# A change to a kernel

A Trainium2 kernel in raw Bass. Each change is traced through the code before it is run; then its result is given, and at the end why.

## The inputs

From the reference program:

~~~python
D_MODEL = 1024
BATCH = 1
SEQ = 256
DEPTH = 1
HEAD_DIM = 64
MIX_WIDTH = D_MODEL
ATT_HEADS = 8
GDN_HEADS = 8
ATT_WIDTH = ATT_HEADS * HEAD_DIM
GDN_WIDTH = GDN_HEADS * HEAD_DIM
MOBA_BLOCK = 256
MOBA_TOPK = 3
MOBA_QCHUNK = 32
GDN_CHUNK = 64
CONV_WIDTH = 4
D_FF = 4 * D_MODEL
REL_BUCKETS = 32
REL_MAX_EXACT = 16
REL_MAX_DIST = 128
EPS = 1e-6
IN_SIZES = [ATT_WIDTH, ATT_WIDTH, ATT_WIDTH, 3 * GDN_WIDTH, GDN_WIDTH, GDN_HEADS, GDN_HEADS]
IN_COLS = sum(IN_SIZES)
CONV_WIDTH_2 = D_MODEL
CONV_K = 3
RET_HEADS = 4
RET_QK_DIM = D_MODEL // RET_HEADS
RET_V_DIM = 2 * RET_QK_DIM
RET_QK = RET_HEADS * RET_QK_DIM
RET_V = RET_HEADS * RET_V_DIM
CHUNK = 128
ROPE_BASE = 10000.0
D_FF_2 = -(-8 * D_MODEL // (3 * 256)) * 256
IN_SIZES_2 = (CONV_WIDTH_2, CONV_WIDTH_2, CONV_WIDTH_2, RET_QK, RET_QK, RET_V, RET_V, D_MODEL, D_MODEL)
N_IN = sum(IN_SIZES_2)
_drawn_inputs = setup_inputs
def setup_inputs(seed=0):
    out = dict(first_inputs(seed))
    for name, value in second_inputs(seed + 1).items():
        if name != "x":
            out[name + "_2"] = value
    return out
def setup_inputs(seed=0):
    import zlib
    import numpy as np
    out = dict(_drawn_inputs(seed))
    spreads = {}
    factors = {'g_ret_2': 6.306, 'g_ffn_2': 3.732}
    for name, (base, spread) in spreads.items():
        noise = np.random.default_rng([zlib.crc32(name.encode()), seed]).standard_normal(out[name].shape)
        drawn = base * np.exp(spread * noise) if base else spread * noise
        out[name] = __import__('jax').numpy.asarray(drawn.astype(out[name].dtype))
    for name, factor in factors.items():
        out[name] = (out[name] * factor).astype(out[name].dtype)
    return out
~~~

## The kernel

This version passes the check below. Parts that the changes do not touch are left out, as marked.

~~~python
import math
from contextlib import ExitStack
import numpy as np
import concourse.bass as bass
from concourse import mybir
F32 = mybir.dt.float32
FR = mybir.dt.float32r
ALU = mybir.AluOpType
ACT = mybir.ActivationFunctionType
AXX = mybir.AxisListType.X
EPS = 1e-6
S = 256
D = 1024
RR = 3
HR = 4
AHEAD = 2
U = 2048
NEG = -1e30
def buckets():
    d = np.arange(256)
# ... lines 21 to 26 stand in the diff
    i = np.arange(128)[:, None]
    j = np.arange(128)[None, :]
    low = (i // (2 * s) == j // (2 * s)) & (i // s % 2 == 1) & (j // s % 2 == 0)
    return (low | (i == j)).astype(np.float32)
# ... lines 31 to 102 left out
PLAN = plan()
# ... lines 104 to 109 left out
NSM = _at
class Line:
    def __init__(self, sem):
        self.sem, self.at, self.strict = sem, {}, False
    def begin(self, e):
        self.e, self.n, self.met, self.arrivals = e, 0, {}, {}
    def tick(self, *names):
        self.n += 1
        for name in names:
            self.at[name] = self.n
        return 1
    def mark(self, name):
        self.at[name] = self.n
    def wait_ge(self, by, name):
        value = by.at[name] if self.strict else by.at.get(name, 1)
        if value and self.met.get(by, 0) < value:
            self.met[by] = value
            self.e.wait_ge(by.sem, value)
    def wait_dma(self, sem, value=16):
        if self.arrivals.get(sem, 0) < value:
            self.arrivals[sem] = value
            self.e.wait_ge(sem, value)
# ... lines 132 to 138 left out
def rep(a, m):
    return a.unsqueeze(1).broadcast_to([128, m, a.shape[1]])
# ... lines 141 to 144 left out
def halves(a):
    return a.rearrange("p (a s) -> p a s", a=2)
# ... lines 147 to 158 left out
def memory(nc, top):
    M = Memory()
    def sb(stack, name, shape, dt=F32):
        return stack.enter_context(nc.sbuf_tensor("t_" + name, shape, dt))
    M.banks = top.enter_context(nc.psum_tensor("banks", [128, 8, 512], F32))
    M.bank = [M.banks[:, i, :] for i in range(8)]
    M.raw = sb(top, "raw", [128, RR, U])
    M.wh = sb(top, "wh", [128, HR, U], FR)
    M.wl = sb(top, "wl", [128, HR, U], FR)
    M.hx = sb(top, "hx", [128, 8, 2, S], FR)
    M.hh, M.hl = M.hx[:, :, 0, :], M.hx[:, :, 1, :]
    M.x = sb(top, "x", [128, 2, D])
    M.xt = sb(top, "xt", [128, 2, D])
    M.ident = sb(top, "ident", [128, 128])
    M.small = sb(top, "small", [128, 256])
    st = M.st = sb(top, "st", [128, 128])
    M.half = sb(top, "half", [128, 128])
    hold = sb(top, "hold", [128, 2048])
    M.wbc = hold[:, 0:1024]
    M.rest = M.wbc.rearrange("p (i n) -> p i n", i=2)
    M.junk, M.junk2 = hold[:, 1024:1536], hold[:, 1536:2048]
    M.ms, M.mp, M.part, M.xpart = st[:, 0:2], st[:, 2:4], st[:, 4:8], st[:, 8:12]
    M.lg, M.sp = st[:, 16:24], st[:, 24:32]
    M.mv, M.rs = st[:, 40:44].rearrange("p (n w) -> p n w", w=2), st[:, 44:46]
    with ExitStack() as p1:
        cin = M.cin = sb(p1, "cin", [128, 12, S + 3])
        cout = M.cout = sb(p1, "cout", [128, 12, S])
        tm = M.tm = sb(p1, "tm", [128, 2, 1536])
        kb = M.kb = sb(p1, "kb", [128, 2, 512])
        M.dU = sb(p1, "dU", [128, 16, 128])
# ... lines 189 to 197 stand in the diff
        M.nearby = M.xt[:].rearrange("p t (s n) -> p (t s) n", n=128)
        M.XT = M.xt[:, 0, :].rearrange("p (s n) -> p s n", n=64)
        fold = tab[:, 7:10, :].rearrange("p a n -> p (a n)")
        M.levels = [fold[:, 64 * l:64 * l + 64] for l in range(len(LEVELS))]
        M.same64, M.eye64 = fold[:, 192:256], fold[:, 256:320]
        M.kT = cout1[:, 0:1024].rearrange("p (j s) -> p j s", j=4)
        M.kq = cout1[:, 1024:3072].rearrange("p (j c w n) -> p j c w n", j=4, c=2, w=2)
        M.kd = tm[:, 0, 0:512]
        M.triu, M.nstrict, M.ones, M.near, M.same, delta, M.cap = (tab[:, i, :] for i in range(7))
        M.delta = delta[:, 0:BASE]
        M.ab = M.dU[:, 0:2, :].rearrange("p a n -> p (a n)")
        M.sa, M.eb = (gs[:, i:i + 16].rearrange("p (c h) -> p c h", c=2) for i in (0, 16))
        M.sa1, M.eb1, M.sn = gs[:, 0:16], gs[:, 16:32], gs[:, 32:48]
        M.ea, M.beta, M.graw, M.gcum = gs[:, 48:56], gs[:, 56:72], gs[:, 72:88], gs[:, 88:104]
        M.eg, M.kdx, M.rn, M.so = gs[:, 104:120], gs[:, 120:136], gs[:, 136:168], gs[:, 176:192]
        M.ab_ = M.ng8[:, 0:128].rearrange("p (s i) -> p s i", i=BASE)
        M.xc = M.ng8[:, 128:256].rearrange("p (s i) -> p s i", i=BASE)
        M.pr = M.ng8[:, 256:384].rearrange("p (s i) -> p s i", i=BASE)
        M.co = M.sq[:, 1024:2048]
        M.Ug = [heads(kb[:, g, :]) for g in range(2)]
        M.zt = cout1[:, 0:1024].rearrange("p (c n) -> p c n", c=2)
        M.vn, M.S1 = tm[:, 1, 0:512], tm[:, 1, 512:768]
        M.o_all = M.sq[:, 0:1024].rearrange("p (c n) -> p c n", c=2)
        M.qs, M.r1 = M.sq[:, 1024:1536], M.sq[:, 1536:2048]
        M.osq = kb[:].rearrange("p c n -> p (c n)")
        with ExitStack() as pa:
            M.qT = sb(pa, "qT", [128, 4, S])
            M.kTa = sb(pa, "kTa", [128, 4, S])
            M.va = sb(pa, "va", [128, 2, 512])
            M.P = sb(pa, "P", [128, 2, 384])
            M.PT = sb(pa, "PT", [128, 2, 384])
            M.T = sb(pa, "T", [128, 2, 384])
# ... lines 230 to 235 left out
        M.up = sb(p2, "up", [128, 2, 512])
        M.tail = sb(p2, "tail", [128, 2, 512])
        M.rl = sb(p2, "rl", [128, 2, 512])
        M.sqb = sb(p2, "sqb", [128, 2, 512])
        M.mh = sb(p2, "mh", [128, 6, S], FR)
        M.ml = sb(p2, "ml", [128, 6, S], FR)
    with ExitStack() as p3:
        M.ya = sb(p3, "ya", [128, 2, D])
        M.Dm = sb(p3, "Dm", [128, 4, 512])
        M.vv = sb(p3, "vv", [128, 2, 512])
# ... lines 246 to 253 left out
            M.rope = sb(pc, "rope", [128, 2, S])
            M.ra = sb(pc, "ra", [128, 2, 2, 512])
            M.dist = M.ra[:, 0, :, :]
        M.gt = sb(p3, "gt", [128, 4, S])
        M.rt = sb(p3, "rt", [128, 2, 512])
        M.ry = sb(p3, "ry", [128, 4, S])
        M.rh = sb(p3, "rh", [128, 4, S], FR)
        M.rlo = sb(p3, "rlo", [128, 4, S], FR)
        M.sg = sb(p3, "sg", [128, 2, 2, 512])
        M.gh = sb(p3, "gh", [128, 8, S], FR)
        M.gl_ = sb(p3, "gl_", [128, 8, S], FR)
        M.bn = sb(p3, "bn", [128, 2, 8])
    with ExitStack() as p4:
        M.gl = sb(p4, "gl", [128, 2, 512])
        M.gsum = sb(p4, "gsum", [128, 2, 512])
        M.usum = sb(p4, "usum", [128, 2, 512])
        M.gtail = sb(p4, "gtail", [128, 2, 512])
        M.utail = sb(p4, "utail", [128, 2, 512])
        M.fh = sb(p4, "fh", [128, 4, S], FR)
        M.fl = sb(p4, "fl", [128, 4, S], FR)
    return M
def build(nc, A, out):
    with ExitStack() as top:
        M = memory(nc, top)
        PE, AC, DV, PO = (Line(top.enter_context(nc.semaphore(n + "_done"))) for n in ("pe", "act", "dve", "pool"))
# ... lines 279 to 285 stand in the diff
        bank, st, gs, tab, ident = M.bank, M.st, M.gs, M.tab, M.ident
        acc = [[0, 1], [2, 3]]
        TAPS = [("tap", a, 3) for a in range(8)]
        def par(name):
            a, w = SM[name]
            return M.small[:, a:a + w]
        def tensor(e):
            q = PE
            q.begin(e)
            free, turn, unit = [None] * 8, [0], [0]
            def take(tile, b=None):
                if b is None:
                    b = 4 + turn[0] % 4
                    turn[0] += 1
                at[tile] = b
                return b
            def opened(b):
                if free[b]:
                    q.wait_ge(*free[b])
            def drain(b, by, name):
                free[b] = (by, name)
            def next_unit():
                i = unit[0]
                unit[0] += 1
                return i
            def all_of(by, name):
                return lambda k: q.wait_ge(by, name)
            def transpose(o, i):
                q.wait_dma(LD["ident"])
                return e.transpose(o, i, ident[:])
            def b_unit(tile, arrived, by, name, kind="B", to=None, mid=None, halved=False):
                b, i = take(tile, to), next_unit()
                assert PLAN[i][0] == kind, (i, PLAN[i], tile)
                h = i % HR
                nt = 1 if kind == "Z" else 2
                q.wait_ge(*((AC, ("hi", i, 0)) if halved else (DV, ("lo", i))))
                opened(b)
                def steps(ks, ns):
                    return [(c, k, n) for k in ks for c in range(nt) for n in ns]
                if halved:
                    order = steps(range(4), (0, 1)) + steps(range(4), (2,)) + steps(range(4, 8), range(3))
                else:
                    order = [(c, k, n) for c in range(nt) for k in range(8) for n in range(3)]
                for n_, (c, k, n) in enumerate(order):
                    if halved and n_ == 8 * nt:
                        q.wait_ge(DV, ("lo", i, 0))
                    elif halved and n_ == 12 * nt:
                        q.wait_ge(DV, ("lo", i))
                    arrived(k)
                    w, a = ((0, 0), (0, 1), (1, 0))[n]
                    if halved:
                        first, last = n_ == 0, n_ == len(order) - 1
                    else:
                        first, last = k == 0 and n == 0, k == 7 and n == 2
                    m = e.matmul(bank[b][:, c * S:c * S + S],
                                 W[w][:, h, k * 128 * nt + c * 128:k * 128 * nt + c * 128 + 128],
                                 H[a][:, k, :], start=first, stop=last, skip_group_check=halved)
                    if n_ == len(order) - 1:
                        m.then_inc(q.sem, q.tick(tile, ("unit", i)))
                    if mid and n_ == 23:
                        mid()
                drain(b, by, name)
# ... lines 348 to 370 left out
                        m.then_inc(q.sem, q.tick(tile, ("unit", i)))
# ... lines 372 to 398 left out
                                m.then_inc(q.sem, q.tick((name, t), *[("unit", i)] * t))
                    if n_ in hooks:
                        hooks[n_]()
            def a_pair(name, act, arrived, ks, outs, hooks={}, ahead=0):
# ... lines 403 to 406 left out
                steps = [(0, kk, n, c) for kk in range(2) for n in range(3) for c in range(2)]
# ... lines 408 to 410 left out
                for t, n_ in order:
                    u, kk, n, c = steps[n_]
# ... lines 413 to 423 left out
                        m.then_inc(q.sem, q.tick((name, t, c), *[("unit", i0 + 1)] * (t * c)))
                    elif kk == 1 and n == 2 and c == 1:
                        m.then_inc(q.sem, q.tick(*[("unit", i0)] * t))
# ... lines 427 to 433 left out
                    drain(outs[t][0], *drains[t])
            def constants(n):
# ... lines 436 to 458 stand in the diff
                assert PLAN[i0][0] == PLAN[i0 + 1][0] == "C"
                for t in range(2):
                    bs = [take(("turn", g, t, 0), 2 * t), take(("turn", g, t, 1), 2 * t + 1),
                          take(("turn", g, t, 2)), take(("turn", g, t, 3))]
                    for p, b in enumerate(bs):
                        opened(b)
                        for k in tiles_of(p):
                            q.wait_ge((DV, AC)[p // 2], ("xn", g, t, p // 2))
                            m = transpose(bank[b][:, place(k)[1]], M.xt[:, t, k * 128:k * 128 + 128])
                        m.then_inc(q.sem, q.tick(("turn", g, t, p)))
                        drain(b, DV, ("xl", g, t, tiles_of(p)[1]))
                    bo = take(("first", g, t))
                    opened(bo)
                    for k in range(8):
                        q.wait_ge(DV, ("lo", i0 + k // 4))
                        for n, (a, w) in enumerate(((0, 0), (0, 1), (1, 0))):
                            q.wait_ge(DV, ("xl", g, t, k))
# ... lines 476 to 478 left out
                            if n == 2 and k == 3:
                                m.then_inc(q.sem, q.tick(*[("unit", i0)] * t))
# ... lines 481 to 497 stand in the diff
                q.wait_ge(AC, "ab")
# ... lines 499 to 504 stand in the diff
                    opened(b)
                    for a in range(4):
# ... lines 507 to 509 left out
                    drain(b, AC, ("sq" if w < 2 else "tm", w, c))
            def queries_and_keys():
# ... lines 512 to 520 stand in the diff
                    q.wait_ge(DV, "graw")
                    e.matmul(bank[b][:, 0:16], M.triu, M.graw, start=True, stop=True)
                    e.matmul(bank[b][:, 16:32], M.ones, M.graw, start=True, stop=True).then_inc(q.sem, q.tick("sums"))
                    drain(b, DV, "kdx0")
# ... lines 525 to 544 left out
                    m.then_inc(q.sem, q.tick(("kT", c, w)))
                    drain(b, AC, ("kT", c, w))
# ... lines 547 to 553 stand in the diff
                    r = slice(64 * w, 64 * w + 64)
                    e.matmul(bank[b][:, 0:128], M.qT[r, p, 0:128], M.kTa[r, p, 0:128], start=True, stop=True)
                for w, b in enumerate(bs):
                    r = slice(64 * w, 64 * w + 64)
                    e.matmul(bank[b][:, 128:384], M.qT[r, p, 128:256], M.kTa[r, p, :], start=True,
                             stop=True).then_inc(q.sem, q.tick(("S", 2 * p + w)))
# ... lines 560 to 581 left out
            for g in range(0, 8, 2):
                bs = [take(("KQ", g + w), None if g < 4 else g + w - 4) for w in range(2)]
# ... lines 584 to 634 left out
                    m.then_inc(q.sem, q.tick(("U", l, g)))
# ... lines 636 to 694 left out
            def after_state():
# ... lines 696 to 713 left out
                for which in range(2):
                    bs = [take(("onto", which, w)) for w in range(2)]
# ... lines 716 to 830 left out
            for h in range(4):
# ... lines 832 to 836 left out
                bs = [take(("rv", h, n), None if h else n) for n in range(2)]
# ... lines 838 to 888 left out
                    m.then_inc(q.sem, q.tick(("turn", "ffn", t, p)))
                    drain(b, DV, ("xl", "ffn", t, tiles_of(p)[1]))
# ... lines 891 to 922 left out
                        m.then_inc(q.sem, q.tick((tile, 0), ("unit", i)))
# ... lines 924 to 939 left out
        def scalar(e):
            q = AC
            q.begin(e)
            done, unit = [0], [0]
            def hi(upto):
                while done[0] < min(upto + 1, len(PLAN)):
# ... lines 946 to 949 left out
                    q.wait_dma(raw_in[r], 16 * (i // RR + 1))
                    if i >= HR:
                        q.wait_ge(PE, ("unit", i - HR))
                    e.copy(M.wh[:, h, 0:n], M.raw[:, r, 0:n]).then_inc(q.sem, q.tick(("hi", i)))
# ... lines 954 to 969 stand in the diff
            q.at["junk"] = 0
            def norm_x(g, t):
                norm_half(g, t, 0)
                norm_half(g, t, 1)
            def norm_half(g, t, c):
                q.wait_ge(DV, ("add", g, t, c))
                square_of(M.x[:, t, cols(c)], M.xpart[:, 2 * t + c:2 * t + c + 1], ("xsq", g, t, c))
            def scale_x(g, t):
# ... lines 978 to 990 stand in the diff
                if k % 4 >= 2:
                    q.wait_ge(DV, ("xl", g, t, k - 2))
                e.activation(M.hh[:, k, t * 128:t * 128 + 128], bank[at["turn", g, t, p]][:, c], ACT.Copy,
                             scale=w[:, k:k + 1]).then_inc(q.sem, q.tick(("xh", g, t, k)))
            def between(g, w, taken, dst):
                def squares(t, c):
                    q.wait_ge(PE, (("mix" if g == "mlp" else "mlp"), t, c))
                    if (t, c) == (1, 1):
                        q.wait_ge(DV, ("m", g, t, c))
                    square_of(bank[2 * t + c][:], M.part[:, 2 * t + c:2 * t + c + 1], ("psq", g, t, c))
# ... lines 1001 to 1013 left out
                for t in range(2):
                    q.wait_ge(PE, ("first", g, t))
                    e.copy(dst[:, t, :], bank[at["first", g, t]][:]).then_inc(q.sem, q.tick(taken(t)))
# ... lines 1017 to 1034 stand in the diff
                o = M.cout[:, 2 * u:2 * u + 2, :]
                e.activation(o, o, ACT.Silu).then_inc(q.sem, q.tick(("silu", u)))
            def token_major(w):
                for c in range(2):
                    b = at["tm", w, c]
                    q.wait_ge(PE, ("tm", w, c))
                    e.copy(M.tm[:, c, w * 512:w * 512 + 512], bank[b][:]).then_inc(q.sem, q.tick(("tm", w, c)))
# ... lines 1042 to 1047 left out
            for u in range(6):
# ... lines 1049 to 1052 left out
                elif u == 0:
                    q.wait_ge(DV, "sn0")
                    e.activation(M.sn, M.sn, ACT.Exp).then_inc(q.sem, q.tick("sn1"))
                    q.wait_ge(DV, "eb")
                    e.activation(M.eb1, M.eb1, ACT.Exp, scale=-1.0).then_inc(q.sem, q.tick("eb1"))
                    q.wait_dma(LD["small"])
# ... lines 1059 to 1084 stand in the diff
                e.activation((M.qT, M.kTa)[u // 2][:, 2 * (u % 2):2 * (u % 2) + 2, :], halves(bank[at["qk", u]][:]),
                             ACT.Copy, scale=(0.125, 1.0)[u // 2]).then_inc(q.sem, q.tick(("qk", u)))
            next_unit()
            token_major(2)
# ... lines 1089 to 1095 stand in the diff
            for c in range(2):
                for w, dst in enumerate((M.kT[:, :, c * 128:c * 128 + 128], M.kq[:, :, c, 0, :], M.kq[:, :, c, 1, :])):
                    q.wait_ge(PE, ("kT", c, w))
                    e.copy(dst, quarters(bank[at["kT", c, w]][:])).then_inc(q.sem, q.tick(("kT", c, w)))
# ... lines 1100 to 1114 left out
            def att_out(p):
                q.wait_ge(PE, ("PV", p))
                q.wait_ge(PE, "w_in read")
                e.copy(M.hh[:, p, :], bank[3][:, 0:256]).then_inc(q.sem, q.tick(("oh", p)))
            for i in range(2):
                q.wait_ge(PE, ("co", i))
                e.copy(M.co[:, i * 512:i * 512 + 512], bank[i][:]).then_inc(q.sem, q.tick(("co", i)))
            next_unit()
            att_exp(0)
# ... lines 1124 to 1130 stand in the diff
            for g in range(2):
                q.wait_ge(PE, ("Xt", g))
                e.copy(M.X[:, 8 * g:8 * g + 8, :], heads(bank[at["Xt", g]][:])).then_inc(q.sem, q.tick(("X", 0, g)))
# ... lines 1134 to 1170 left out
            def gated_norm(c, name):
                q.wait_ge(DV, name)
                e.activation(M.osq[:, c * 512:c * 512 + 512], M.o_all[:, c, :], ACT.Square,
                             scale=0.125).then_inc(q.sem, q.tick(("osq", c)))
# ... lines 1175 to 1355 left out
        def vector(e):
            q = DV
            q.begin(e)
            done, unit = [0], [0]
            def lo(upto):
                while done[0] < min(upto + 1, len(PLAN)):
# ... lines 1362 to 1365 left out
                    q.wait_dma(raw_in[r], 16 * (i // RR + 1))
                    q.wait_ge(AC, ("hi", i))
                    e.tensor_tensor(M.wl[:, h, 0:n], M.raw[:, r, 0:n], M.wh[:, h, 0:n].bitcast(F32),
                                    ALU.subtract).then_inc(q.sem, q.tick(("lo", i)))
            def next_unit():
                lo(unit[0] + AHEAD)
                unit[0] += 1
# ... lines 1373 to 1379 stand in the diff
                                ALU.subtract).then_inc(q.sem, q.tick(("lo", i, p), *[("lo", i)] * p))
            def tt(o, a, b, op, *names):
                return e.tensor_tensor(o, a, b, op).then_inc(q.sem, q.tick(*names))
            def ts(o, a, s1, s2, op0, op1, *names):
                if op1 is None:
                    return e.tensor_scalar(o, a, s1, None, op0).then_inc(q.sem, q.tick(*names))
                return e.tensor_scalar(o, a, s1, s2, op0, op1).then_inc(q.sem, q.tick(*names))
            def stt(o, a, s, b, op0, op1, *names):
                return e.scalar_tensor_tensor(out=o, in0=a, scalar=s, in1=b, op0=op0,
                                              op1=op1).then_inc(q.sem, q.tick(*names))
            def norm_x(g, t):
                q.wait_ge(AC, ("xsq", g, t, 1))
                stt(M.ms[:, t:t + 1], M.xpart[:, 2 * t:2 * t + 1], EPS, M.xpart[:, 2 * t + 1:2 * t + 2], ALU.add,
                    ALU.add, ("ms", g, t))
# ... lines 1394 to 1406 stand in the diff
                    q.wait_ge(AC, ("xh", g, t, k))
                    stt(M.hl[:, k, t * 128:t * 128 + 128], bank[at["turn", g, t, p]][:, c], w[:, k:k + 1],
                        M.hh[:, k, t * 128:t * 128 + 128].bitcast(F32), ALU.mult, ALU.subtract, ("xl", g, t, k))
# ... lines 1410 to 1428 left out
            def between(g, w, arrived):
# ... lines 1430 to 1443 left out
                scale_x(g, 1)
                trailing_of_x(g, 1, range(8), w)
                lo_half(0)
# ... lines 1447 to 1453 stand in the diff
                e.scalar_tensor_tensor(out=M.junk2, in0=M.x[:, t, cols(0)], scalar=1.0 / 1024, in1=M.x[:, t, cols(0)],
                                       op0=ALU.mult, op1=ALU.mult, accum_out=M.xpart[:, 2 * t:2 * t + 1]).then_inc(
# ... lines 1456 to 1477 stand in the diff
                next_unit()
                if u == 0:
# ... lines 1480 to 1489 left out
                elif u == 5:
                    for c in range(2):
                        for w in range(2):
                            q.wait_ge(AC, ("sq", w, c))
                    e.tensor_reduce(M.rn, heads(M.sq), AXX, ALU.add).then_inc(q.sem, q.tick("rn0"))
# ... lines 1495 to 1507 stand in the diff
                    q.wait_ge(q, "gc")
                    tt(M.kdx, bank[b][:, 16:32], M.gcum, ALU.subtract, "kdx0")
                elif u == 3:
# ... lines 1511 to 1914 left out
        def gpsimd(e):
            q = PO
            q.begin(e)
            def tt(o, a, b, op, *names):
                return e.tensor_tensor(o, a, b, op).then_inc(q.sem, q.tick(*names))
# ... lines 1920 to 1922 left out
            def rstd(g, t):
                q.wait_ge(DV, ("ms", g, t))
                root(M.ms[:, t:t + 1], ("rstd", g, t))
            def load_T(h):
                skew, dst = A["skew"], M.Ts[h % 4]
                q.wait_dma(LD["skew"])
                if h >= 4:
                    q.wait_ge(DV, ("P", h - 4))
                e.dma_start(dst[:, 128:384], bass.AP(skew.tensor, h * 128 * 384 + 127,
                                                     [[383, 128], [1, 256]])).then_inc(LD[f"T{h}"], 16)
                e.dma_start(dst[:, 0:128], bass.AP(skew.tensor, h * 128 * 384 + 255,
                                                   [[383, 128], [1, 128]])).then_inc(LD[f"T{h}"], 16)
# ... lines 1935 to 1938 left out
            e.dma_start(M.rb, A["rbT"]).then_inc(LD["rbT"], 16)
            rstd("in", 0)
            rstd("in", 1)
            e.dma_start(tab[:], A["tab"].rearrange("p (a n) -> p a n", n=128)).then_inc(LD["tab"], 16)
            q.wait_ge(DV, "row")
            e.dma_start(A["scr"], M.rrow).then_inc(LD["scr"], 16)
            q.wait_dma(LD["scr"])
# ... lines 1946 to 1951 stand in the diff
                o = heads(M.tm[:, c, 1024:1536])
                q.wait_ge(AC, ("tm", 2, c))
                q.wait_ge(DV, "beta")
                tt(o, o, bc(M.beta[:, 8 * c:8 * c + 8], 64), ALU.mult, ("vb", c))
            for c in range(2):
                z = heads(M.zz[:, c, :])
# ... lines 1958 to 1968 stand in the diff
            e.dma_start(M.wbc, A["post_mix"].partition_broadcast(128)).then_inc(LD["post_mix"], 16)
            for c in range(2):
# ... lines 1971 to 1986 left out
            for h in range(4):
                for w, dst in enumerate((M.qr, M.kr)):
                    va, vb = halves(M.ra[:, w, 0, :]), halves(M.ra[:, w, 1, :])
# ... lines 1990 to 2011 left out
        def sync(e):
# ... lines 2013 to 2015 left out
            def weights(i):
                r = i % RR
                if i >= RR:
# ... lines 2019 to 2028 stand in the diff
                    q.wait_ge(by, ("out", t))
                    e.dma_start(out[t * 128:t * 128 + 128, a], M.xt[:, t, a]).then_inc(s_out, 16)
# ... lines 2031 to 2041 left out
def kernel(**inputs):
# ... lines 2043 to 2045 left out
    W = np.empty((len(PLAN), 128, U), np.float32)
# ... lines 2047 to 2057 left out
    small = np.empty((128, NSM), np.float32)
    def put(name, a):
        small[:, SM[name][0]:SM[name][0] + SM[name][1]] = a
    for name, key in (("pre_mix", "pre_mix_norm"), ("pre_mlp", "pre_mlp_norm"), ("g_mix", "g_mix_2"),
                      ("g_ffn", "g_ffn_2"), ("g_ret", "g_ret_2")):
        put(name, g[key][0].reshape(-1, 128).T)
    put("conv1", g["conv_w"][0].reshape(4, 12, 128).transpose(2, 1, 0).reshape(128, 48))
    put("conv2", g["w_conv_2"][0].reshape(3, 8, 128).transpose(2, 1, 0).reshape(128, 24))
# ... lines 2066 to 2074 stand in the diff
        "post_mlp": np.ascontiguousarray(g["post_mlp_norm"][0]),
        "g_final": np.ascontiguousarray(g["g_final_2"]),
    }
    nc = bacc.Bacc("TRN2", target_bir_lowering=False, num_devices=1)
    A = {n: nc.dram_tensor("in_" + n, a.shape, F32, kind="ExternalInput").ap() for n, a in arrays.items()}
# ... lines 2080 to 2085 left out
~~~

## The check

Each version is built for the chip and then run in the instruction-level simulator with its race detector on. The run must end, and the outputs must be finite and agree with the reference within bounds. A version can fail by a data race, a semaphore race, a deadlock, NaN or inf, wrong values, a read of memory that it has not written, or a refusal by the build. The simulator fills memory that was never written with NaN and refuses most reads of bytes that still belong to an earlier tile. The race detector takes semaphore waits and drains, with what follows from them, as order. Queue order serves between TensorE's matmuls and transposes, except in the row-tile case below; on another engine it does not order a compute instruction's write after an earlier compute instruction's read, whatever the distance. It also counts as data races, when nothing orders them, two engines on one PSUM bank and 32-partition quadrant, reads included; two matmuls from different row tiles of one tiling mode into one bank and quadrant; and two Pool instructions in which different Q7 cores both read or both write the same 16 partitions, the cores being counted from each operand's start partition. A wait on an engine's compute instruction covers its earlier compute instructions. Most reads of SBUF or PSUM bytes last written under another tensor's name are refused, padding included.

## Change 1, to the kernel above

~~~diff
--- before.py
+++ after.py
@@ -21,6 +21,8 @@
     large = 16 + (np.log(np.maximum(d, 1).astype(np.float32) / np.float32(16))
                   / np.float32(math.log(128 / 16)) * np.float32(16)).astype(np.int32)
     return np.where(d < 16, d, np.minimum(large, 31))
+SPLIT = 3
+BY_VECTOR = (0, 5)
 BASE = 8
 LEVELS = (8, 16, 32)
 def level_mask(s):
@@ -189,9 +191,11 @@
         M.AT = hold[:].rearrange("p (s n) -> p s n", n=128)
         tab = M.tab = sb(p1, "tab", [128, 10, 128])
         gs = M.gs = sb(p1, "gs", [128, 256])
+        M.rbc = sb(p1, "rbc", [128, S])[:]
         cin1 = cin[:].rearrange("p a b -> p (a b)")
         cout1 = cout[:].rearrange("p a s -> p (a s)")
         M.ng8 = kb[:, 0, 0:384]
+        M.xT = cout1[:, 0:8 + 8 * S]
         M.X = cin1[:, 0:1024].rearrange("p (s n) -> p s n", s=16)
         M.sq = cin1[:, 0:2048]
         M.zz = cin1[:, 2048:3072].rearrange("p (t n) -> p t n", t=2)
@@ -279,7 +283,8 @@
         raw_in = [top.enter_context(nc.semaphore(f"raw_in{i}")) for i in range(RR)]
         LD = {n: top.enter_context(nc.semaphore("in_" + n)) for n in (
             "x0", "x1", "small", "ident", "tab", "onehot", "neg", "rbT", "scr", "skew", "post_mix", "post_mlp",
-            "dist", "rope", "g_final", *(f"T{h}" for h in range(8)))}
+            "dist", "rope", "g_final", "xTa", "xTb", *(f"T{h}" for h in range(8)),
+            *(f"W{i}a" for i in range(SPLIT)))}
         s_out = top.enter_context(nc.semaphore("out_written"))
         at = {}
         H, W = (M.hh, M.hl), (M.wh, M.wl)
@@ -436,23 +441,6 @@
                 q.wait_ge(PO, "half")
                 for i in range(n):
                     e.matmul(bank[3][:, 0:128], M.half[:], M.half[:], start=True, stop=True)
-            def turn_x(g):
-                bs = [take(("turn", g, p)) for p in range(4)]
-                for b in bs:
-                    opened(b)
-                for t in range(2):
-                    for p, b in enumerate(bs):
-                        for kk in range(2):
-                            k = 2 * p + kk
-                            q.wait_ge((DV, AC)[p // 2], ("xn", g, t, p // 2))
-                            m = transpose(bank[b][:, kk * S + t * 128:kk * S + t * 128 + 128],
-                                          M.xt[:, t, k * 128:k * 128 + 128])
-                            if kk == 1 and t == 1:
-                                m.then_inc(q.sem, q.tick(("turn", g, p)))
-                    if t == 0:
-                        constants(4)
-                for p, b in enumerate(bs):
-                    drain(b, DV, ("xl", g, 2 * p + 1))
             def between(g, drains):
                 i0 = next_unit()
                 next_unit()
@@ -481,17 +469,36 @@
                             elif n == 2 and k == 7:
                                 m.then_inc(q.sem, q.tick(("first", g, t), *[("unit", i0 + 1)] * t))
                     drain(bo, *drains[t])
-            constants(14)
-            turn_x("in")
-            b = take("bias", 0)
+            constants(9)
+            x_in = lambda k: q.wait_ge(DV, ("xl", "in", k))
+            b, i = take("ab", 1), next_unit()
             opened(b)
-            q.wait_dma(LD["onehot"])
-            q.wait_dma(LD["rbT"])
-            e.matmul(bank[b][0:8, 0:384], M.rb, M.oh, start=True, stop=True).then_inc(q.sem, q.tick("bias"))
-            drain(b, DV, "row")
-            constants(1)
-            x_in = lambda k: q.wait_ge(DV, ("xl", "in", k))
-            b_unit("ab", x_in, AC, "ab", "Z", to=1, halved=True)
+            steps = [(k, n) for n in range(3) for k in range(4)] + [(k, n) for n in (0, 2, 1) for k in range(4, 8)]
+            for k, n in steps:
+                q.wait_ge(*((DV, ("lo", i, k // 4)) if n == 2 else (AC, ("hi", i, k // 4))))
+                q.wait_ge(*((DV, ("xl", "in", k)) if n == 1 else (AC, ("xh", "in", k))))
+                w, a = ((0, 0), (0, 1), (1, 0))[n]
+                m = e.matmul(bank[b][:, 0:S], W[w][:, i % HR, k * 128:k * 128 + 128], H[a][:, k, :],
+                             start=(k, n) == steps[0], stop=(k, n) == steps[-1])
+            m.then_inc(q.sem, q.tick("ab", ("unit", i)))
+            drain(b, AC, "ab")
+            def bias_row():
+                b = take("bias", 0)
+                opened(b)
+                q.wait_dma(LD["onehot"])
+                q.wait_dma(LD["rbT"])
+                e.matmul(bank[b][0:8, 0:384], M.rb, M.oh, start=True, stop=True).then_inc(q.sem, q.tick("bias"))
+                drain(b, DV, "row")
+            def roots():
+                b = take("roots")
+                opened(b)
+                q.wait_dma(LD["ident"])
+                for t in range(2):
+                    q.wait_ge(PO, ("rstd", "in", t))
+                    m = e.matmul(bank[b][:, t * 128:t * 128 + 128], M.ms[:, t:t + 1].broadcast_to([128, 128]), ident[:],
+                                 start=True, stop=True)
+                m.then_inc(q.sem, q.tick("roots"))
+                drain(b, AC, "rbc")
             def gates():
                 b = take("gates")
                 opened(b)
@@ -499,6 +506,7 @@
                 transpose(bank[b][:, 0:128], M.ab[:, 0:128])
                 transpose(bank[b][:, 128:256], M.ab[:, 128:256]).then_inc(q.sem, q.tick("gates"))
                 drain(b, DV, "eb")
+                bias_row()
             def token_major(w):
                 for c in range(2):
                     b = take(("tm", w, c), 2 * w + c if w < 2 else None)
@@ -512,9 +520,9 @@
                 token_major(0)
                 token_major(1)
             for u in range(6):
-                b_unit(("conv", u), x_in, AC, ("cin", u), halved=u == 0,
-                       mid=gates if u == 0 else queries_and_keys if u == 5 else None)
-                if u == 1:
+                b_unit(("conv", u), x_in, *((DV, ("cin", u)) if u in BY_VECTOR else (AC, ("cq", u))), halved=u < 2,
+                       mid=gates if u == 0 else roots if u == 1 else queries_and_keys if u == 5 else None)
+                if u == 2:
                     b = take("sums")
                     opened(b)
                     q.wait_dma(LD["tab"])
@@ -547,7 +555,7 @@
             b_unit(("qk", 1), x_in, AC, ("qk", 1))
             def att_scores(p):
                 bs = [take(("S", 2 * p + w)) for w in range(2)]
-                q.wait_ge(AC, ("qk", 3))
+                q.wait_ge(PO, ("qs", 2 + p // 2))
                 for b in bs:
                     opened(b)
                 for w, b in enumerate(bs):
@@ -954,16 +962,20 @@
             def next_unit():
                 hi(unit[0] + AHEAD)
                 unit[0] += 1
-            def hi_halves(n=U):
+            def hi_half(p, n=U):
                 i, n = done[0], n // 2
-                done[0] += 1
-                q.wait_dma(raw_in[i % RR], 16 * (i // RR + 1))
+                done[0] += p
+                if i < SPLIT and p == 0:
+                    q.wait_dma(LD[f"W{i}a"])
+                else:
+                    q.wait_dma(raw_in[i % RR], 16 * (i // RR + 1))
                 if i >= HR:
                     q.wait_ge(PE, ("unit", i - HR))
-                for p in range(2):
-                    e.copy(M.wh[:, i % HR, p * n:p * n + n],
-                           M.raw[:, i % RR, p * n:p * n + n]).then_inc(
-                               q.sem, q.tick(("hi", i, p), *[("hi", i)] * p))
+                e.copy(M.wh[:, i % HR, p * n:p * n + n],
+                       M.raw[:, i % RR, p * n:p * n + n]).then_inc(q.sem, q.tick(("hi", i, p), *[("hi", i)] * p))
+            def hi_halves():
+                hi_half(0)
+                hi_half(1)
             def square_of(a, o, name):
                 q.wait_ge(q, "junk")
                 e.activation(M.junk, a, ACT.Square, scale=1.0 / 32, accum_out=o).then_inc(q.sem, q.tick(name, "junk"))
@@ -978,13 +990,6 @@
                 q.wait_ge(PO, ("rstd", g, t))
                 e.activation(M.xt[:, t, cols(1)], M.x[:, t, cols(1)], ACT.Copy,
                              scale=M.ms[:, t:t + 1]).then_inc(q.sem, q.tick(("xn", g, t, 1)))
-            def turn_x(g, w):
-                for k in range(8):
-                    b = at["turn", g, k // 2]
-                    q.wait_dma(LD["small"])
-                    q.wait_ge(PE, ("turn", g, k // 2))
-                    e.activation(M.hh[:, k, :], bank[b][:, k % 2 * S:k % 2 * S + S], ACT.Copy,
-                                 scale=w[:, k:k + 1]).then_inc(q.sem, q.tick(("xh", g, k)))
             def leading_of_x(g, t, k, w):
                 p, c = place(k)
                 q.wait_ge(PE, ("turn", g, t, p))
@@ -1017,18 +1022,29 @@
                     if t == 0:
                         hi(unit[0] + 3)
                         unit[0] += 2
-            e.dma_start(ident[:], A["ident"]).then_inc(LD["ident"], 16)
-            e.dma_start(M.small[:, 0:NSM], A["small"]).then_inc(LD["small"], 16)
+            def leading_of_tokens(*ks):
+                for k in ks:
+                    q.wait_dma(LD["xTa"])
+                    if k >= 4:
+                        q.wait_dma(LD["xTb"])
+                    e.activation(M.hh[:, k, :], M.xT[:, 8 + k * S:8 + k * S + S], ACT.Copy,
+                                 scale=M.xT[:, k:k + 1]).then_inc(q.sem, q.tick(("xh", "in", k)))
+            leading_of_tokens(0, 1)
+            hi_half(0, 1024)
+            leading_of_tokens(2, 3, 4, 5)
+            hi_half(1, 1024)
+            leading_of_tokens(6, 7)
+            hi_halves()
+            q.wait_ge(PE, "ab")
+            e.copy(M.ab, bank[at["ab"]][:, 0:S]).then_inc(q.sem, q.tick("ab"))
+            hi_half(0)
             for t in range(2):
                 q.wait_dma(LD[f"x{t}"])
                 square_of(M.x[:, t, cols(1)], M.xpart[:, 2 * t + 1:2 * t + 2], ("xsq", "in", t, 1))
-                scale_x("in", t)
-            hi_halves(1024)
-            turn_x("in", par("pre_mix"))
-            hi_halves()
-            next_unit()
-            q.wait_ge(PE, "ab")
-            e.copy(M.ab, bank[at["ab"]][:, 0:S]).then_inc(q.sem, q.tick("ab"))
+            hi_half(1)
+            unit[0] += 1
+            q.wait_ge(PE, "roots")
+            e.copy(M.rbc, bank[at["roots"]][:, 0:S]).then_inc(q.sem, q.tick("rbc"))
             cw = par("conv1").rearrange("p (a k) -> p a k", k=4)
             def silu_of(u):
                 q.wait_ge(DV, ("tap", 2 * u + 1, 3))
@@ -1059,26 +1075,31 @@
                     e.activation(M.ea, par("A_log"), ACT.Exp).then_inc(q.sem, q.tick("ea"))
                     q.wait_ge(q, "sn1")
                     e.activation(M.sn, M.sn, ACT.Ln, bias=1.0).then_inc(q.sem, q.tick("sn2"))
-                q.wait_ge(PE, ("conv", u))
-                e.copy(M.cin[:, 2 * u:2 * u + 2, 3:], halves(bank[at["conv", u]][:])).then_inc(
-                    q.sem, q.tick(("cin", u)))
-                q.wait_ge(q, ("cin", u))
+                if u in BY_VECTOR:
+                    by = DV
+                else:
+                    by = PO
+                    q.wait_ge(PE, ("conv", u))
+                    e.copy(M.cin[:, 2 * u:2 * u + 2, 3:], halves(bank[at["conv", u]][:])).then_inc(
+                        q.sem, q.tick(("cq", u)))
+                if u > 2:
+                    if u == 3:
+                        silu_of(0)
+                        silu_of(1)
+                    silu_of(u - 1)
+                q.wait_ge(by, ("cin", u))
                 q.wait_ge(PO, "pad")
                 for i in range(2):
                     a = 2 * u + i
                     e.activation(M.cout[:, a, :], M.cin[:, a, 0:S], ACT.Copy,
                                  scale=cw[:, a, 0:1]).then_inc(q.sem, q.tick(("tap", a, 0)))
-                if u == 1:
+                if u == 2:
                     q.wait_ge(DV, "gc")
                     e.activation(M.eg, M.gcum, ACT.Exp).then_inc(q.sem, q.tick("eg"))
                     q.wait_ge(DV, "kdx0")
                     e.activation(M.kdx, M.kdx, ACT.Exp).then_inc(q.sem, q.tick("kdx"))
-                elif u:
-                    if u == 2:
-                        silu_of(0)
-                    silu_of(u - 1)
-                    if u == 5:
-                        silu_of(5)
+                elif u == 5:
+                    silu_of(5)
             def qk(u):
                 next_unit()
                 q.wait_ge(PE, ("qk", u))
@@ -1089,7 +1110,8 @@
             next_unit()
             for c in range(2):
                 q.wait_ge(PE, ("z", c))
-                e.activation(M.zz[:, c, :], bank[at["z", c]][:], ACT.Silu).then_inc(q.sem, q.tick(("zz", c)))
+                q.wait_ge(PO, ("rstd", "in", c))
+                e.activation(M.zz[:, c, :], bank[at["z", c]][:], ACT.Silu, scale=M.ms[:, c:c + 1]).then_inc(q.sem, q.tick(("zz", c)))
             q.wait_ge(DV, ("dU", 3))
             e.activation(M.dU[:], M.dU[:], ACT.Exp).then_inc(q.sem, q.tick("dexp"))
             qk(0)
@@ -1124,7 +1146,8 @@
             att_exp(1)
             for c in range(2):
                 q.wait_ge(PE, ("va", c))
-                e.copy(M.va[:, c, :], bank[at["va", c]][:]).then_inc(q.sem, q.tick(("va", c)))
+                e.activation(M.va[:, c, :], bank[at["va", c]][:], ACT.Copy,
+                             scale=M.ms[:, c:c + 1]).then_inc(q.sem, q.tick(("va", c)))
                 if c == 0:
                     next_unit()
             att_turn(0)
@@ -1373,7 +1396,10 @@
             def lo_half(p, n=U):
                 i, n = done[0], n // 2
                 done[0] += p
-                q.wait_dma(raw_in[i % RR], 16 * (i // RR + 1))
+                if i < SPLIT and p == 0:
+                    q.wait_dma(LD[f"W{i}a"])
+                else:
+                    q.wait_dma(raw_in[i % RR], 16 * (i // RR + 1))
                 q.wait_ge(AC, ("hi", i, p))
                 a = slice(p * n, p * n + n)
                 e.tensor_tensor(M.wl[:, i % HR, a], M.raw[:, i % RR, a], M.wh[:, i % HR, a].bitcast(F32),
@@ -1394,13 +1420,6 @@
             def scale_x(g, t):
                 q.wait_ge(PO, ("rstd", g, t))
                 ts(M.xt[:, t, cols(0)], M.x[:, t, cols(0)], M.ms[:, t:t + 1], None, ALU.mult, None, ("xn", g, t, 0))
-            def turn_x(g, w):
-                for k in range(8):
-                    b = at["turn", g, k // 2]
-                    q.wait_dma(LD["small"])
-                    q.wait_ge(AC, ("xh", g, k // 2 * 2 + 1))
-                    stt(M.hl[:, k, :], bank[b][:, k % 2 * S:k % 2 * S + S], w[:, k:k + 1], M.hh[:, k, :].bitcast(F32),
-                        ALU.mult, ALU.subtract, ("xl", g, k))
             def trailing_of_x(g, t, ks, w):
                 for k in ks:
                     p, c = place(k)
@@ -1447,7 +1466,15 @@
                 lo_half(1)
                 lo(unit[0] + 3)
                 unit[0] += 2
-            for t in range(2):
+            def trailing_of_tokens(*ks):
+                for k in ks:
+                    q.wait_dma(LD["xTa"])
+                    if k >= 4:
+                        q.wait_dma(LD["xTb"])
+                    q.wait_ge(AC, ("xh", "in", k))
+                    stt(M.hl[:, k, :], M.xT[:, 8 + k * S:8 + k * S + S], M.xT[:, k:k + 1], M.hh[:, k, :].bitcast(F32),
+                        ALU.mult, ALU.subtract, ("xl", "in", k))
+            def squares(t):
                 q.wait_dma(LD[f"x{t}"])
                 if t:
                     q.wait_ge(q, ("xsq", "in", 0, 0))
@@ -1456,22 +1483,31 @@
                                            q.sem, q.tick(("xsq", "in", t, 0)))
                 q.wait_ge(q, ("xsq", "in", t, 0))
                 norm_x("in", t)
-                scale_x("in", t)
+            trailing_of_tokens(0, 1)
             lo_half(0, 1024)
+            trailing_of_tokens(2, 3, 4, 5)
             lo_half(1, 1024)
-            turn_x("in", par("pre_mix"))
+            trailing_of_tokens(6, 7)
             lo_half(0)
             lo_half(1)
             q.wait_ge(PE, "bias")
             q.wait_dma(LD["neg"])
             tt(M.rrow, bank[at["bias"]][0:8, 0:384], M.ng, ALU.add, "row")
-            next_unit()
+            lo_half(0)
+            squares(0)
+            squares(1)
+            lo_half(1)
+            unit[0] += 1
             cw = par("conv1").rearrange("p (a k) -> p a k", k=4)
             rq, rk = (M.rn.rearrange("p (c w h) -> p c w h", c=2, w=2)[:, :, w, :] for w in range(2))
             q.wait_ge(PE, "gates")
+            q.wait_dma(LD["small"])
             pv = halves(bank[at["gates"]][:, 0:256])
-            tt(M.sa, pv[:, :, 112:120], rep(par("dt_bias"), 2), ALU.add, "sa")
-            e.tensor_copy(M.eb, pv[:, :, 120:128]).then_inc(q.sem, q.tick("eb"))
+            for c in range(2):
+                q.wait_ge(PO, ("rstd", "in", c))
+                stt(M.sa[:, c, :], pv[:, c, 112:120], M.ms[:, c:c + 1], par("dt_bias"), ALU.mult, ALU.add, "sa")
+            for c in range(2):
+                ts(M.eb[:, c, :], pv[:, c, 120:128], M.ms[:, c:c + 1], None, ALU.mult, None, "eb")
             q.wait_ge(q, "sa")
             stt(M.sn, M.sa1, -1.0, M.sa1, ALU.mult, ALU.min, "sn0")
             for u in range(6):
@@ -1495,13 +1531,17 @@
                     q.wait_ge(q, "rn0")
                     ts(rq, rq, EPS, 64.0, ALU.add, ALU.mult, "rn1")
                     ts(rk, rk, EPS, None, ALU.add, None, "rn1")
+                if u in BY_VECTOR:
+                    q.wait_ge(PE, ("conv", u))
+                    q.wait_ge(AC, "rbc")
+                    tt(M.cin[:, 2 * u:2 * u + 2, 3:], halves(bank[at["conv", u]][:]), rep(M.rbc, 2), ALU.mult, ("cin", u))
                 for k in range(1, 4):
                     for i in range(2):
                         a = 2 * u + i
                         q.wait_ge(AC if k == 1 else q, ("tap", a, k - 1))
                         stt(M.cout[:, a, :], M.cin[:, a, k:k + S], cw[:, a, k:k + 1], M.cout[:, a, :], ALU.mult,
                             ALU.add, ("tap", a, k))
-                if u == 1:
+                if u == 2:
                     q.wait_ge(PE, "sums")
                     b = at["sums"]
                     e.tensor_copy(M.gcum, bank[b][:, 0:16]).then_inc(q.sem, q.tick("gc"))
@@ -1946,6 +1986,16 @@
             e.dma_start(A["skew"], bass.AP(A["scr"].tensor, 0, [[384, 8], [0, 128], [1, 384]])).then_inc(LD["skew"], 16)
             load_T(0)
             load_T(1)
+            for u in range(6):
+                if u not in BY_VECTOR:
+                    o = M.cin[:, 2 * u:2 * u + 2, 3:]
+                    q.wait_ge(AC, ("cq", u))
+                    q.wait_ge(AC, "rbc")
+                    tt(o, o, rep(M.rbc, 2), ALU.mult, ("cin", u))
+            def scaled(u):
+                o = (M.qT, M.kTa)[u // 2][:, 2 * (u % 2):2 * (u % 2) + 2, :]
+                q.wait_ge(AC, ("qk", u))
+                tt(o, o, rep(M.rbc, 2), ALU.mult, ("qs", u))
             q.wait_ge(DV, "rn1")
             root(M.rn, "rn")
             for c in range(2):
@@ -1958,11 +2008,17 @@
                 q.wait_ge(AC, ("zz", c))
                 q.wait_dma(LD["small"])
                 tt(z, z, rep(par("gdn_w"), 8), ALU.mult, ("zw", c))
+            scaled(0)
             q.wait_ge(AC, ("kT", 1, 2))
             q.wait_ge(AC, "kdx")
             tt(heads(M.kd), heads(M.tm[:, 0, 512:1024]), bc(M.kdx[:, 0:8], 64), ALU.mult, "kd")
+            scaled(1)
+            scaled(2)
             q.wait_ge(DV, "ab_")
-            for h in range(2, 8):
+            load_T(2)
+            load_T(3)
+            scaled(3)
+            for h in range(4, 8):
                 load_T(h)
             for by in (PE, AC, DV):
                 q.wait_ge(by, "attention")
@@ -2019,10 +2075,24 @@
                     q.wait_ge(DV, ("lo", i - RR))
                 n = 1024 if PLAN[i][0] == "Z" else U
                 e.dma_start(M.raw[:, r, 0:n], A["W"][i, :, 0:n]).then_inc(raw_in[r], 16)
+            def half_of(i, p):
+                n = (1024 if PLAN[i][0] == "Z" else U) // 2
+                e.dma_start(M.raw[:, i, p * n:p * n + n], A["W"][i, :, p * n:p * n + n]).then_inc(
+                    raw_in[i] if p else LD[f"W{i}a"], 16)
+            a = 8 + 4 * S
+            e.dma_start(M.xT[:, 0:a], A["xT"][:, 0:a]).then_inc(LD["xTa"], 16)
+            half_of(0, 0)
+            e.dma_start(M.xT[:, a:a + 4 * S], A["xT"][:, a:a + 4 * S]).then_inc(LD["xTb"], 16)
+            half_of(0, 1)
+            half_of(1, 0)
+            half_of(1, 1)
+            e.dma_start(ident[:], A["ident"]).then_inc(LD["ident"], 16)
+            e.dma_start(M.small[:, 0:NSM], A["small"]).then_inc(LD["small"], 16)
+            half_of(2, 0)
             for t in range(2):
                 e.dma_start(M.x[:, t, :], A["x"][t * 128:t * 128 + 128, :]).then_inc(LD[f"x{t}"], 16)
-            weights(0)
-            for i in range(1, len(PLAN)):
+            half_of(2, 1)
+            for i in range(SPLIT, len(PLAN)):
                 weights(i)
             for t in range(2):
                 for by, a in ((AC, slice(0, 384)), (DV, slice(384, 1024))):
@@ -2066,9 +2136,11 @@
     for name, key in (("A_log", "A_log"), ("dt_bias", "dt_bias"), ("dec_f", "dec_f_2"), ("dec_b", "dec_b_2"),
                       ("gdn_w", "gdn_norm_w")):
         put(name, np.broadcast_to(g[key][0], (128, SM[name][1])))
+    xT = g["x"][0].T.reshape(8, 128, S).transpose(1, 0, 2).reshape(128, 8 * S)
+    xT = np.concatenate([g["pre_mix_norm"][0].reshape(8, 128).T, xT], 1)
     onehot, neg = table_onehot()
     arrays = {
-        "W": W, "x": np.ascontiguousarray(g["x"][0]), "small": small, "ident": np.eye(128, dtype=np.float32),
+        "W": W, "x": np.ascontiguousarray(g["x"][0]), "xT": np.ascontiguousarray(xT), "small": small, "ident": np.eye(128, dtype=np.float32),
         "tab": table_gdn(), "onehot": onehot, "neg": neg, "rbT": np.ascontiguousarray(g["rel_bias"].T),
         "dist": table_dist(), "rope": table_rope(),
         "post_mix": np.ascontiguousarray(g["post_mix_norm"][0]),
~~~

### Trace

1. Hunks in order.
 - Constants `SPLIT`, `BY_VECTOR`.
 - Memory: new `rbc` (1 KiB), and `M.xT`, a view of `cout`.
 - Semaphores `xTa`, `xTb`, `W0a..W2a`.
 - TensorE: `turn_x` removed; `ab` written inline in bank 1; `bias_row` moved into `gates`; `roots` in the middle of conv 1; `halved=u < 2`; conv drains changed; `sums` after conv 2; `att_scores` waits on Pool.
 - ScalarE: half-unit splits, `leading_of_tokens`, `rbc` copy, `cq`, moved silus, `zz` and `va` scaled.
 - VectorE: split waits, `trailing_of_tokens`, `squares`, scaled gates, `cin` for u 0 and 5.
 - Pool: in-place scaling of `cin` and q/k, reordered `load_T`.
 - Sync and host: split loads and the `xT` array.

2. Space. Permanent tensors: raw 24576 + wh 32768 + wl 32768 + hx 16384 + x 8192 + xt 8192 + ident 512 + small 1024 + st 512 + half 512 + hold 8192 = 133632. p1: cin 12432 + cout 12288 + tm 12288 + kb 4096 + dU 8192 + tab 5120 + gs 1024 + rbc 1024 = 56464. Printed pa: 3×4096 + 3×3072 = 21504. Sum 211600 against about 208 KiB usable (the Trainium skill's SBUF page). That leaves about 1,200 bytes, and lines 230 to 235 are left out. `Ts` needs four 384-column slots and is loaded partly after `ab_`, which suggests views. The total cannot be completed; this stays a risk.

3. `xT` contents. The host puts 8 norm columns first, then `[p, k, s]`. The first DMA covers columns 0 to 1032, which is the weights plus k 0..3; the second covers 1032 to 2056. k=3 ends at 8+1024=1032 and waits `xTa`; k=4 starts at 1032 and waits `xTb` as well. k=7 ends at 2056, inside `cout`'s 3072. All under the name `t_cout`, written by DMA before the first read.

4. Does a tap overwrite `xT` while it is still read? Tap 0 of u=0 writes cout columns 0..511 on ScalarE. ScalarE first waits DV `("cin", 0)`, which follows every `trailing_of_tokens` on VectorE. Each trailing read waited for AC `("xh", "in", k)`, so ScalarE's own reads are ordered before its write too, not merely by its queue. Closed.

5. Half units. Unit 0 has n=1024, so halves of 512; units 1 and 2 have halves of 1024. `half_of(i, 0)` raises `W{i}a` to 16, `half_of(i, 1)` raises `raw_in[i]` to 16. `hi_half(0)` and `lo_half(0)` wait the first, p=1 waits the second. `done` goes 0→1→2→3 on both engines, then `unit[0] += 1` gives 1, as `next_unit` left it. Unit 3 waits `raw_in[0]` at 32, and its DMA waits DV `("lo", 0)`. No semaphore mixes two loads in flight.

6. `ab` matmuls. 24 steps: k 0..3 for n 0,1,2, then k 4..7 for n 0,2,1. n=0 uses wh·hh with `hi` and `xh`; n=1 wh·hl with `hi` and `xl`; n=2 wl·hh with `lo` and `xh`. All names exist. One start at (0,0), one stop at (7,1), the same 256 columns throughout. Correct.

7. Start-up cycle? ScalarE passes units 0 and 1 without waiting on PE, then waits `ab`. VectorE passes units 0 and 1, then waits `bias`. PE reaches `bias` at conv 0's step 23, needing `("lo", 1, 0)` and AC `ab`, both issued by then. VectorE then does `("lo", 2, 0)`, `squares`, `("lo", 2)`. ScalarE supplies `xsq` before `hi_half(1)`. Pool supplies `rstd`; conv 1's step 23 needs `hi 2,0`, `lo 2,0` and `rstd`; ScalarE then copies `rbc`. No cycle.

8. `roots`. The stationary operand is `ms[k]` repeated over 128 columns, the moving one `ident`: out[m,n] = rstd[n] for every m. PE waits `ident` and both `rstd` ticks. Two starts in one bank: the Trainium skill's PSUM page says that only bits, not data, are cleared, and the first group is finished. Columns t·128 match tokens. The copy to `rbc` waits `roots`.

9. Banks. conv 0→4, gates→5, conv 1→6, roots→7, conv 2→4 (waits DV `cin 0`), sums→5 (waits `eb`), conv 3→6 (waits `cq 1`), conv 4→7 (waits `rbc`), conv 5→4 (waits `cq 2`). Bias in bank 0 drains by `row`; `ab` in bank 1 by AC `ab`. `token_major` opens 0 to 3 later, by then against the decay tiles' drains, DV `("dU", g)`. Closed.

10. `cin`. For u 1..4 ScalarE writes columns 3 onward, Pool waits `cq` and `rbc` and multiplies in place in SBUF, ScalarE waits PO `("cin", u)` before tap 0, and VectorE waits AC tap 0. For u 0 and 5 VectorE reads one PSUM and one SBUF input, which is legal, and tap 0 waits it. `pad` is still waited.

11. Silu order and `sq`. u=3 runs silus 0,1,2; u=4 runs 3; u=5 runs 4, then 5 at the end. PE's mid-conv-5 token transposes need q and k, units 0..3, whose silus are out before u=5. `M.sq` overlays cin 0..7: ScalarE's silu 3 waited DV `("tap", 7, 3)`, which itself follows tap 0 and Pool's `cin 3`. VectorE waits for `sq` before `cin 5`, and PE can finish conv 5 without either engine's u=5 work.

12. `sums` after conv 2: VectorE does its taps, waits `sums`, ticks `gc` and `kdx0`; ScalarE waits those after its u=2 taps. Lines 1480 to 1489 and 1511 on are left out; an early use of `gc` there would matter but is not shown.

13. Scale coverage. Conv, q/k by `rbc`; z and v by `ms[:, c:c+1]` per token; the gates by `ms` with `dt_bias` added after. Those are all seven `IN_SIZES` parts. AC waited both `rstd` at `zz`, so `va` needs no other. The second `sa` and `eb` ticks are the ones waited. `small` is waited by VectorE at the gates, by ScalarE in u=0 before the taps, and by Pool before `zw`.

14. q/k scaling. `att_scores(p)` waits `("qs", 2 + p // 2)`; for p 0,1 that covers qs 0,1,2, for p 2,3 all four. Pool reaches `scaled(3)` after `ab_` and `load_T(2)`, `load_T(3)`, which have no P wait; `load_T(4)` with its `("P", 0)` wait follows. A cycle would need `ab_` to hang on `att_scores(2)`; that order is left out, though heads 2 and up already needed T loaded after `ab_`.

15. Where `rb`, `oh`, `ng`, `rrow` lie is left out. An overlap with `cout` or `dU` columns 0..255 would now clash, since `xT` and `ab` are written before `bias`. Nothing printed shows one.

16. Weighing: no printed line yields a fault. The residual risks are hidden aliases, the margin of about 1,200 bytes and the hidden order around `ab_`. The riskiest new access is `xT` inside `cout`, closed by ScalarE's wait on DV `("cin", 0)`. A pass is forecast.

Verdict before the run: it passes the check (chance of passing: 77 in 100).

### Result

The version passed the check.

## Why change 1 passed

A near version deadlocked:

~~~text
DeadlockException: Deadlock detected!
simulate(): machine quiescent with 30 timeline(s) still parked — deadlock:
  core 0 I-1642: parked on SemWait { wait: SyncWait { sync_type: semaphore, id: 101, ant_name: Some("act_done"), wait_mode: sem_ge_imm, wait_value: Some(34), wait_reg: None }, receive_overhead_ns: 7 }
  core 0 I-3426: parked on SemWait { wait: SyncWait { sync_type: semaphore, id: 102, ant_name: Some("dve_done"), wait_mode: sem_ge_imm, wait_value: Some(53), wait_reg: None }, receive_overhead_ns: 12 }
[cut]
~~~

From that version to this one:

~~~diff
--- before.py
+++ after.py
@@ -1083,10 +1083,5 @@
                     e.copy(M.cin[:, 2 * u:2 * u + 2, 3:], halves(bank[at["conv", u]][:])).then_inc(
                         q.sem, q.tick(("cq", u)))
-                if u == 2:
-                    q.wait_ge(DV, "gc")
-                    e.activation(M.eg, M.gcum, ACT.Exp).then_inc(q.sem, q.tick("eg"))
-                    q.wait_ge(DV, "kdx0")
-                    e.activation(M.kdx, M.kdx, ACT.Exp).then_inc(q.sem, q.tick("kdx"))
-                elif u > 2:
+                if u > 2:
                     if u == 3:
                         silu_of(0)
@@ -1099,5 +1094,10 @@
                     e.activation(M.cout[:, a, :], M.cin[:, a, 0:S], ACT.Copy,
                                  scale=cw[:, a, 0:1]).then_inc(q.sem, q.tick(("tap", a, 0)))
-                if u == 5:
+                if u == 2:
+                    q.wait_ge(DV, "gc")
+                    e.activation(M.eg, M.gcum, ACT.Exp).then_inc(q.sem, q.tick("eg"))
+                    q.wait_ge(DV, "kdx0")
+                    e.activation(M.kdx, M.kdx, ACT.Exp).then_inc(q.sem, q.tick("kdx"))
+                elif u == 5:
                     silu_of(5)
             def qk(u):
~~~

In the conv loop ScalarE and VectorE feed each other inside one trip. For `u == 2` VectorE waits for `("tap", a, 0)` before its taps, and only after them computes `gc` and `kdx0`. ScalarE produces tap 0 and consumes `gc`. It must therefore issue the taps before `q.wait_ge(DV, "gc")`. The passing version does: its `if u == 2:` block stands after the `("tap", a, 0)` activations.

The near version put that block before them. ScalarE then waits for `gc`, VectorE waits for tap 0, and neither moves. The message fits: `act_done` >= 34 is likely VectorE's wait for `("tap", 4, 0)`. Counting the near version's printed ScalarE ticks, with one weight unit per trip, gives `cq` of u=2 as 31, `eg` 32, `kdx` 33 and that tap 34. `dve_done` >= 53 is likely TensorE's wait for `("lo", 6)` at conv 5, which VectorE would issue only in its trip u=3, behind the wait it is stuck at.

The deciding rule comes from the code: each engine's stream stops at an unmet wait, so a producer must precede a wait that depends on it. Nothing here relies on a checker rule; the near version would likely hang on a chip too (not run).

The trace in hindsight. The forecast was right. Step 12 holds the deciding fact, "ScalarE waits those after its u=2 taps", but states it without saying that the reverse order would close a cycle. Step 16 instead ranks `xT` inside `cout` as riskiest; that access was sound, yet it is not where the near version broke. The pass settles the margin of about 1,200 bytes in step 2, the hidden aliases in step 15 and the order around `ab_` in step 14, as far as the build and the simulator check them. Those three steps rested on left-out lines, as did step 12 for an early use of `gc` and step 11 for ScalarE's left-out branches.

To carry over. When a change moves a cross-engine exchange to another loop trip, check within that trip that each engine issues what the other needs before it waits for the other's later result.
